# A change to a kernel

A Trainium2 kernel in raw Bass. Each change is traced through the code before it is run; then its result is given, and at the end why.

## The inputs

From the reference program:

~~~python
D_MODEL = 1024
BATCH = 1
SEQ = 512
DEPTH = 1
ATTN_HEADS = 8
ATTN_HEAD_DIM = 64
ATTN_WIDTH = ATTN_HEADS * ATTN_HEAD_DIM
IDX_HEADS = 8
IDX_DIM = 64
TOPK_MAX = 256
Q_BLOCK = 128
REL_BUCKETS = 32
REL_MAX_DISTANCE = 128
RWKV_HEADS = 8
RWKV_HEAD_DIM = 64
RWKV_WIDTH = RWKV_HEADS * RWKV_HEAD_DIM
DECAY_LORA = 64
AAA_LORA = 64
GATE_LORA = 160
FFN_HIDDEN = ((8 * D_MODEL + 3 * 256 - 1) // (3 * 256)) * 256
RMS_EPS = 1e-6
GN_EPS = 64e-5
ATTN_SPLITS = (ATTN_WIDTH, ATTN_WIDTH, ATTN_WIDTH, IDX_HEADS * IDX_DIM, IDX_DIM, IDX_HEADS)
RWKV_SPLITS = (RWKV_WIDTH, RWKV_WIDTH, RWKV_WIDTH, DECAY_LORA, AAA_LORA, GATE_LORA)
ATTN_IN = sum(ATTN_SPLITS)
RWKV_IN = sum(RWKV_SPLITS)
GATE_IN = 2 * D_MODEL
IN_WIDTH = ATTN_IN + RWKV_IN + GATE_IN
_first_inputs = first_inputs
_narrow_inputs = first_inputs
CHUNK = 64
D_RNN = 1280
RNN_HEADS = 20
RNN_HEAD_DIM = D_RNN // RNN_HEADS
CONV_WIDTH = 4
LRU_C = 8.0
D_SGU = 1024
SGU_GROUPS = 8
SGU_BLOCK = 128
N_BRANCH = 2
def setup_inputs(seed=0):
    out = dict(first_inputs(seed))
    for name, value in second_inputs(seed + 1).items():
        if name != "x":
            out[name + "_2"] = value
    for name, value in third_inputs(seed + 2).items():
        if name != "x":
            out[name + "_3"] = value
    return out
def setup_inputs(seed=0):
    import zlib
    import numpy as np
    out = dict(_drawn_inputs(seed))
    spreads = {}
    factors = {'norm_mix_g_2': 2.677,
     'lru_lambda_2': 82.104,
     'a_log_3': 2.977,
     'g_norm_mlp_3': 2.869,
     'conv_w_2': 26.448,
     'conv_b_2': 55.36,
     'lru_w_a_2': 29.344,
     'lru_b_a_2': 64.0,
     'lru_w_x_2': 25.672,
     'lru_b_x_2': 64.0,
     'w_branch_a_2': 8.0}
    for name, (base, spread) in spreads.items():
        noise = np.random.default_rng([zlib.crc32(name.encode()), seed]).standard_normal(out[name].shape)
        drawn = base * np.exp(spread * noise) if base else spread * noise
        out[name] = __import__('jax').numpy.asarray(drawn.astype(out[name].dtype))
    for name, factor in factors.items():
        out[name] = (out[name] * factor).astype(out[name].dtype)
    return out
~~~

## The kernel

This version passes the check below. Parts that the changes do not touch are left out, as marked.

~~~python
from contextlib import ExitStack
import numpy as np
import concourse.bass as bass
from concourse import mybir
F32 = mybir.dt.float32
F32R = mybir.dt.float32r
ALU = mybir.AluOpType
ACT = mybir.ActivationFunctionType
P = 128
T = 512
NT = T // P
D = 1024
DC = D // P
HD = 64
# ... lines 15 to 33 left out
EARLY_2, EARLY_M, EARLY_L = 8, 5, 8
# ... lines 35 to 93 left out
    def up(self, sem):
        self.made[sem.name] = self.made.get(sem.name, 0) + 1
        return 1
    def own(self, sem):
        return self.made[sem.name]
    def next(self, sem, k=1):
        self.seen[sem.name] = self.seen.get(sem.name, 0) + k
        return self.seen[sem.name]
def program(nc, a, out):
    ctx = ExitStack()
    with ctx:
# ... lines 105 to 122 left out
        work = ctx.enter_context(nc.sbuf_tensor("work", [P, NW * T], F32))
# ... lines 124 to 126 left out
        bank = [ctx.enter_context(nc.psum_tensor(f"bank{i}", [P, T], F32)) for i in range(8)]
        sems = {}
        def S(name):
            if name not in sems:
                sems[name] = ctx.enter_context(nc.semaphore(name))
            return sems[name]
        psum_for = {"act": S("psum_for_act"), "dve": S("psum_for_dve"),
                    "act_beside": S("beside_for_act"), "dve_beside": S("beside_for_dve")}
# ... lines 135 to 137 left out
        def W(i, n=1):
            if i >= NW:
                g, k = divmod(i - NW, DC)
                return (x_raw if g else xh_plain)[:, k:k + n, :].rearrange("p c t -> p (c t)")
            return work[:, i * T:(i + n) * T]
# ... lines 143 to 167 left out
        def feed_forward(up, n_up, down, parts):
            ups = [(up, n_up * sum(parts[:p]), n_up * k, DC) for p, k in enumerate(parts)]
            downs = [(f"{down}_{p}", 0, DC, k) for p, k in enumerate(parts)]
            return [ups[0]] + [x for p in range(1, len(parts)) for x in (ups[p], downs[p - 1])] + [downs[-1]]
        AHEAD_M, AHEAD_L, IN_GDN, FIRST_D = 16, 16, (16, 16), 12
# ... lines 173 to 177 left out
        stream += [("w_in_m", 0, 18, DC), ("w_gates3", 0, EARLY_M, DC), ("w_in_l", 0, 16, DC),
                   ("w_gates3", EARLY_M, EARLY_L, DC), ("w_in_d", 0, FIRST_D, DC),
                   ("w_gates3", EARLY_M + EARLY_L, IN_GDN[0] // DC, DC), ("w_in_d", FIRST_D, 16 - FIRST_D, DC),
                   ("w_gates3", EARLY_M + EARLY_L + IN_GDN[0] // DC,
                    24 - EARLY_M - EARLY_L - IN_GDN[0] // DC, DC), ("w_merge3", 0, 16, 0),
                   ("w_out3", 0, DC, DC)]
        stream += feed_forward("w_up3", 1, "w_down3", PARTS2)
        total_slabs = sum(x[2] for x in stream)
# ... lines 186 to 210 left out
        entries = {
            "in_a": (32, "mix1", list(range(40, 48)), list(range(48, 56)), (56, 57, 58)),
            "up1_0": (0, "ffn1", list(range(32, 40)), [50, 51, 52, 53, 54, 55, 60, 61], (48, 49, 58)),
            "in_b": (0, "mix2", list(range(24, 32)), list(range(32, 40)), (40, 41, 42)),
            "up2_0": (0, "ffn2", list(range(37, 45)), [24, 25, 26, 27, 28, 45, 46, 47], (48, 49, 58)),
            "in_m": (0, None, list(range(40, 48)), list(range(48, 56)), (56, 57, 58)),
            "up3_0": (0, "ffn3", list(range(26, 34)), list(range(40, 48)), (48, 49, 50)),
# ... lines 218 to 223 stand in the diff
        def in_attention(g):
            n = AFTER_ATTENTION * DC
            return n * (g + 1) // (8 * NT) - n * g // (8 * NT)
        KEYS, SQUARES, RK, LOW_RANK = 8, 4, 0, (12, 61, 30)
        UV_AHEAD = 2
# ... lines 229 to 241 left out
        VALUES = (60, 61, 16, 17)
# ... lines 243 to 248 left out
        def _(pe):
# ... lines 250 to 254 left out
            def hand(b, who):
                handed[who] += 1
                last[b] = (evac_by[who], handed[who])
                return 1
            def mark(stage):
                handed_at[stage] = dict(handed)
            def product(b, weights, moving, start, stop):
                wh, wl = weights
                mh, ml = moving
                first = pe.matmul(bank[b][:, :], wh, mh, start=start, stop=False)
                pe.matmul(bank[b][:, :], wh, ml, start=False, stop=False)
                end = pe.matmul(bank[b][:, :], wl, mh, start=False, stop=stop)
                return first, end
            def dense(stage, n_slabs, kc, moving, whos, ready):
# ... lines 269 to 273 left out
                def some(i, count, first):
                    for j in range(count):
                        slot = (base + j) % RING
                        pe.wait_ge(S("slab_split"), i * RING + (base + j + 1))
                        if first:
# ... lines 279 to 304 left out
            early = [0]
            early_blocks = [None]
            def early_gates(products):
                for _ in range(products):
                    t, k = divmod(early[0], DC)
                    b = t % 4
                    if k == 0:
                        slot = slabs[0] % RING
                        slabs[0] += 1
                        pe.wait_ge(S("slab_split"), slabs[0])
                        if last[b]:
                            pe.wait_ge(*last[b])
                        early_blocks[0] = slot
                    slot, at = early_blocks[0], slice(k * P, (k + 1) * P)
                    one, ins = product(b, (slab_high[:, slot, at], slab_low[:, slot, at]), (xh[:, k, :], xl[:, k, :]),
                                       k == 0, k == DC - 1)
                    if k == 0:
                        one.then_inc(begun, 1)
                    if k == DC - 1:
                        ins.then_inc(S("gate_done"), 1)
                        last[b] = (S("gate_out"), t + 1)
                    early[0] += 1
            def merge(name, nb, high, low, n_tiles):
                layout = merge_slabs[name]
                mark(name)
                for j in range(DC):
                    at, left, c = -1, 0, 0
                    for g, width in enumerate(n_tiles):
# ... lines 333 to 351 left out
                        ins.then_inc(psum_for["dve"], hand(b, "dve"))
            def merge_1(low):
                mark("w_merge1")
                base, slots = handed["dve"], {}
                for j, g in MERGE_1:
# ... lines 357 to 372 left out
                    ins.then_inc(psum_for["dve"], hand(b, "dve"))
                    last[b] = (evac_by["dve"], base + 2 * j + g + 1)
            def sum_tiles(tiles, b, who, lhsT, ready=None):
# ... lines 376 to 381 left out
                ins.then_inc(psum_for[who], hand(b, who))
                return last[b]
            def turn(parts, b, who, row=0):
                if last[b]:
                    pe.wait_ge(*last[b])
                for in_, at in parts:
                    m, f = in_.shape[0], in_.shape[-1]
                    ins = pe.transpose(bank[b][0:f, at:at + m], in_, ident[row:row + m, row:row + m])
                ins.then_inc(psum_for[who], hand(b, who))
                return last[b]
            def norm(stage):
                sum_tiles([W(entries[stage][4][0])], 4, "act", ones, S("squares_ready"))
            def entry(stage):
                high, low = entries[stage][2:4]
                mark(f"{stage}_entry")
                for j in range(RING):
# ... lines 398 to 412 left out
                    ins.then_inc(psum_for["dve"], hand(j, "dve"))
# ... lines 414 to 422 left out
            def turn_start(x, first):
                pe.wait_ge(S("inverse_start"), n.next(S("inverse_start")))
                waits = []
                for hf in range(2):
                    if last[first + hf]:
                        pe.wait_ge(*last[first + hf])
                    for q in range(4):
                        for r in (slice(0, HD), slice(HD, P)):
                            h = 4 * hf + q
                            ins = pe.matmul(bank[first + hf][r, q * HD:(q + 1) * HD],
                                            W(x + 1)[r, h * HD:(h + 1) * HD], ident[r, r], start=True, stop=True)
                    ins.then_inc(psum_for["act"], hand(first + hf, "act"))
                    waits.append([last[first + hf]])
                return waits
            def merge_levels(x, tt, am, off, waits, beside):
# ... lines 438 to 442 left out
                for lv in range(1, 7):
# ... lines 444 to 446 left out
                    for hf in halves:
# ... lines 448 to 462 left out
                        ins.then_inc(psum_for["act"], hand(4 + hf, "act"))
# ... lines 464 to 466 left out
                    for hf in halves:
                        pe.wait_ge(*products[hf])
                        if lv == 6:
# ... lines 470 to 473 left out
                            ins.then_inc(psum_for["dve"], hand(4 + hf, "dve"))
                            waits[hf].append(last[4 + hf])
                            continue
                        for b, lhs, rhs in ((6 + hf, xT, tt), (4 + hf, tt, xT)):
# ... lines 478 to 483 left out
                            ins.then_inc(psum_for["dve"], hand(b, "dve"))
                            waits[hf].append(last[b])
                return waits[0] + waits[1]
            def whole_inverse(waits, fresh):
                for w in waits:
                    pe.wait_ge(*w)
                pe.wait_ge(S("inverse_whole"), n.next(S("inverse_whole"), 2))
                if fresh:
                    pe.wait_ge(S("inverse_zero"), n.next(S("inverse_zero")))
# ... lines 493 to 497 left out
            def slab_alone(b):
# ... lines 499 to 507 left out
                ins.then_inc(psum_for["act"], hand(b, "act"))
            def bias_table():
                pe.wait_ge(S("const_ready"), n.next(S("const_ready"), 16))
                pe.wait_ge(S("bias_loads"), n.next(S("bias_loads"), 32))
                for b, (at, w) in ((6, (0, T)), (7, (T, P))):
                    if last[b]:
                        pe.wait_ge(*last[b])
                    pe.matmul(bank[b][0:8, 0:w], W(61)[0:BUCKETS, 0:8],
                              work[0:BUCKETS, 59 * T + at:59 * T + at + w], start=True, stop=True)\
                        .then_inc(psum_for["act"], hand(b, "act"))
            def flips(heads):
                for h in heads:
                    pe.wait_ge(*last[6 + h % 2])
                    pe.matmul(bank[6 + h % 2][:, :], C("flip"), W(40 + h), start=True, stop=True)\
                        .then_inc(psum_for["act"], hand(6 + h % 2, "act"))
            def index_score(i, h):
                r = slice(HD * (h % 2), HD * (h % 2) + HD)
                pe.wait_ge(*last[4 + h % 2])
                pe.matmul(bank[4 + h % 2][:, 0:(i + 1) * P], W(12 + h // 2)[r, i * P:(i + 1) * P],
                          W(30 + h % 2)[r, 0:(i + 1) * P], start=True, stop=True)\
                    .then_inc(psum_for["act"], hand(4 + h % 2, "act"))
# ... lines 529 to 531 left out
            def logits(g):
# ... lines 533 to 536 left out
                pe.matmul(bank[4 + g % 2][:, 0:(i + 1) * P], W(h // 2)[r, i * P:(i + 1) * P], W(4 + h // 2)[r,
                    0:(i + 1) * P], start=True, stop=True)\
                    .then_inc(psum_for["dve"], hand(4 + g % 2, "dve"))
# ... lines 540 to 585 left out
            def rates(c):
                s = slice(c * P, (c + 1) * P)
                for e in range(2):
# ... lines 589 to 591 left out
                    pe.matmul(bank[b][:, :], W(LOW_RANK[0])[r, s], W(28)[r, :], start=True, stop=True)\
                        .then_inc(psum_for["act_beside"], hand(b, "act_beside"))
# ... lines 594 to 615 left out
            for c in range(4):
# ... lines 617 to 620 left out
                pe.matmul(bank[c][:, :], W(LOW_RANK[2])[0:32, s], W(31)[0:32, :], start=False, stop=True)\
                    .then_inc(psum_for["act"], hand(c, "act"))
# ... lines 623 to 629 left out
            def masked_products(ch, heads):
                cs = slice(ch * P, (ch + 1) * P)
                for h in heads:
# ... lines 633 to 637 left out
                    pe.matmul(bank[b][:, 2 * P:4 * P], W(12 + h // 2)[r, cs], rhs, start=True, stop=True)\
                        .then_inc(psum_for["dve_beside"], hand(b, "dve_beside"))
                if 7 in heads:
                    mark(f"products{ch}")
            def turn_operands(ch):
                cs = slice(ch * P, (ch + 1) * P)
                turned_at[ch] = [turn([(W(src + c)[:, cs], c * P) for c in range(4)], b, "act_beside")
                                 for src, b in ((8, 0), (12, 1), (24, 2))]
            def right_side(ch):
# ... lines 647 to 657 left out
                for c, par in pairs:
# ... lines 659 to 661 left out
                    if c == 3:
                        ins.then_inc(psum_for["dve_beside"], hand(par, "dve_beside"))
            def inverse_times(ch):
# ... lines 665 to 669 left out
                for h in range(8):
                    hs = slice(h * HD, (h + 1) * HD)
                    ins = pe.matmul(bank[2][:, hs], W(WHOLE[ch % 2], 2)[:, h * P:(h + 1) * P], W(57)[:, hs],
                                    start=True, stop=True)
                ins.then_inc(psum_for["act_beside"], hand(2, "act_beside"))
            def outputs(ch):
# ... lines 676 to 683 left out
                for c, par in pairs:
                    ins = pe.matmul(at(c, par), W(30)[:, cols(c, par)],
                                    W(PRODUCTS[ch % 2] + 2 * c + par)[:, 3 * P:4 * P], start=False, stop=(c == 3))
                    if c == 3:
                        ins.then_inc(psum_for["act_beside"], hand(par, "act_beside"))
            def state(ch):
# ... lines 690 to 696 left out
                ins.then_inc(psum_for["dve_beside"], hand(3, "dve_beside"))
            masked_products(0, range(8))
            start_at = turn_start(LEVEL_X[0], 6)
            for ch in range(NT):
                def beside(lv, ch=ch):
# ... lines 702 to 717 left out
            for c in range(4):
                if last[4 + c % 2]:
                    pe.wait_ge(*last[4 + c % 2])
                pe.matmul(bank[4 + c % 2][:, :], pair, W(58 + c), start=True, stop=True)\
                    .then_inc(psum_for["dve"], hand(4 + c % 2, "dve"))
# ... lines 723 to 743 left out
            for c in range(RC):
                for w, b in ((51, 4), (56, 5)):
                    if last[b]:
                        pe.wait_ge(*last[b])
                    pe.matmul(bank[b][:, :], W(w, 5)[:, c * P:(c + 1) * P], W(21 + c), start=True, stop=True)\
                        .then_inc(psum_for["act"], hand(b, "act"))
# ... lines 750 to 758 left out
            def mixed(groups):
                for g in groups:
# ... lines 761 to 765 left out
                    ins.then_inc(psum_for["dve"], hand(b, "dve"))
# ... lines 767 to 796 left out
            def decay_row(h):
                if last[5]:
                    pe.wait_ge(*last[5])
                pe.matmul(bank[5][:, :], C("sel", h * P, P)[0:4, :], W(22)[0:4, :], start=True, stop=True)\
                    .then_inc(psum_for["dve"], hand(5, "dve"))
            def scores(h, blocks):
                for s in blocks:
                    if last[6 + s % 2]:
                        pe.wait_ge(*last[6 + s % 2])
                    pe.matmul(bank[6 + s % 2][:, s * P:T], W(4 + h)[:, s * P:(s + 1) * P], W(h)[:, s * P:T],
                        start=True, stop=True)\
                        .then_inc(psum_for["dve"], hand(6 + s % 2, "dve"))
            def floor_row(h):
                pe.wait_ge(*last[6])
                pe.matmul(bank[6][:, :], C("sel", h * P, P)[0:4, :], W(24)[0:4, :], start=True, stop=True)\
                    .then_inc(psum_for["act"], hand(6, "act"))
                mark(f"floor{h}")
            def sums(h):
                pe.wait_ge(S("weights_ready"), n.next(S("weights_ready")))
                for lhs, b, who in ((ones, 5, "act"), (None, 4, "dve")):
# ... lines 817 to 821 left out
                    ins.then_inc(psum_for[who], hand(b, who))
# ... lines 823 to 841 left out
            for c in range(4):
                if last[4 + c % 2]:
                    pe.wait_ge(*last[4 + c % 2])
                pe.matmul(bank[4 + c % 2][:, :], W(40)[64:80, c * P:(c + 1) * P], W(16)[64:80, :], start=True,
                    stop=True)\
                    .then_inc(psum_for["act"], hand(4 + c % 2, "act"))
# ... lines 848 to 851 left out
            def weighted_values(h):
# ... lines 853 to 859 left out
                ins.then_inc(psum_for["act"], hand(6, "act"))
            def squares_sum(h):
# ... lines 862 to 864 left out
                pe.matmul(bank[7][:, :], ones, W(42 + h % 2), start=True, stop=True)\
                    .then_inc(psum_for["act"], hand(7, "act"))
            weights_at = {}
            lvl = 0
            for i, (h, half) in enumerate(GLA_STEPS):
# ... lines 870 to 873 left out
                early_gates(IN_GLA + (half < 2))
# ... lines 875 to 891 left out
                ins.then_inc(psum_for["dve"], hand(b, "dve"))
# ... lines 893 to 903 left out
            turn([(W(ROW)[32:36, t * P:(t + 1) * P], 4 * t) for t in range(NT)], 5, "dve", row=32)
# ... lines 905 to 908 left out
            for hf in range(2):
                for c in range(4):
                    sum_tiles([W(4 * hf + c)], 4 + c, "act", ones, S("qk_square"))
                early_gates(IN_GDN[0] // 2)
            dense("in_d_rest", 16 - FIRST_D, DC, xnk, ["act"], None)
            mark("gdn_slabs_done")
            pe.wait_ge(S("kq_ready"), n.next(S("kq_ready")))
            pe.wait_ge(S("values_scaled"), n.next(S("values_scaled")))
            for t in range(NT):
# ... lines 918 to 944 stand in the diff
                if ch:
                    pe.wait_ge(*state)
                    if last[4]:
                        pe.wait_ge(*last[4])
                    for h in range(4):
                        ins = pe.matmul(bank[4][:, hs[h]], W(8 + h)[:, cs], W(41)[:, hs[h]], start=True, stop=True)
                    ins.then_inc(psum_for["dve"], hand(4, "dve"))
                    early_gates(STATE_GATES[ch][0])
                    pe.wait_ge(*last[4])
                if last[5]:
                    pe.wait_ge(*last[5])
                for h in range(4):
                    ins = pe.matmul(bank[5][:, hs[h]], W(22 + ch)[:, hs[h]], W(39 if ch else VALUES[0])[:, hs[h]],
                                    start=True, stop=True)
                ins.then_inc(psum_for["act"], hand(5, "act"))
                early_gates(STATE_GATES[ch][1])
                if last[6]:
                    pe.wait_ge(*last[6])
                if ch:
                    for h in range(4):
                        pe.matmul(bank[6][:, hs[h]], W(41)[:, hs[h]], W(30 + h)[:, cs], start=(h == 0), stop=False)
                pe.wait_ge(*last[5])
                if ch < NT - 1:
                    if last[7]:
                        pe.wait_ge(*last[7])
                    for h in range(4):
                        ins = pe.matmul(bank[7][:, hs[h]], W(18 + ch)[:, hs[h]], W(40)[:, hs[h]], start=True, stop=True)
                    ins.then_inc(psum_for["dve"], hand(7, "dve"))
                    state = last[7]
                for h in range(4):
                    ins = pe.matmul(bank[6][:, hs[h]], W(40)[:, hs[h]], mats[:, h, ch, 1, :],
                                    start=(ch == 0 and h == 0), stop=(h == 3))
                ins.then_inc(psum_for["act"], hand(6, "act"))
                early_gates(STATE_GATES[ch][2])
            for c in range(4):
                sum_tiles([W(43 + 2 * c)], 4 + c, "act", ones, S("y_square"))
            early_gates(56 * DC - early[0])
# ... lines 982 to 1038 left out
        def _(act):
# ... lines 1040 to 1043 left out
            def high_part(s, i=0):
                slot = s % RING
                act.wait_ge(landed[slot], i * 16 + 16 * (s // RING + 1))
                act.copy(slab_high[:, slot, :], slab[:, slot, :]).then_inc(S("slab_high"), 1)
# ... lines 1048 to 1059 left out
            def steps_of(stage, n_slabs, body=None, peel=False):
# ... lines 1061 to 1069 left out
                first = 1 if peel else 0
# ... lines 1071 to 1081 left out
            early = [0, 0]
            HELD_BACK = (14, 15)
            def send_gate():
# ... lines 1085 to 1091 left out
                act.copy(staging[:, s, :], bank[t % 4][:, :]).then_inc(S("gate_out"), 1)
# ... lines 1093 to 1095 left out
            def send_gates(products, until=None):
                ready = early[1] // DC
                early[1] += products
                while early[0] < (ready if until is None else until):
                    send_gate()
# ... lines 1101 to 1104 left out
            def copy_tiles(stage, total, dst, fn=None):
                base = tiles(stage)
                def evacuate(i, b):
                    act.wait_ge(psum_for["act"], i * RING + (base + b + 1))
                    if fn is None:
                        act.copy(dyn(dst, i * RING + b), bank[b][:, :]).then_inc(evac, 1)
# ... lines 1111 to 1116 left out
            def x_tile(stage, c, sem, value):
# ... lines 1118 to 1129 left out
                if high:
                    act.wait_ge(S("raw_gained"), n.next(S("raw_gained")))
                    act.copy(WR(high[c]), W(low[c])).then_inc(S("raw_high"), n.up(S("raw_high")))
# ... lines 1133 to 1139 left out
            def norm(stage):
# ... lines 1141 to 1159 left out
                if entries[stage][2]:
                    for c in range(DC):
                        act.wait_ge(S("xn_raw"), n.next(S("xn_raw")))
                        act.copy(xh[:, c, :], x_raw[:, c, :]).then_inc(S("xn_high"), n.up(S("xn_high")))
# ... lines 1164 to 1219 left out
            def x_high(c):
                _, _, high, low, _ = entries["in_a"]
                act.wait_ge(S("raw_gained"), n.next(S("raw_gained")))
                act.copy(WR(high[c]), W(low[c])).then_inc(S("raw_high"), n.up(S("raw_high")))
# ... lines 1224 to 1244 left out
            def bias_table():
                for o, b, w in ((W(57), 6, T), (W(58), 7, P)):
                    act.wait_ge(psum_for["act"], n.next(psum_for["act"]))
                    act.copy(o[0:8, 0:w], bank[b][0:8, 0:w]).then_inc(evac, n.up(evac))
# ... lines 1249 to 1257 left out
            for p in range(A_ALONE, A_SLABS):
                high_turn()
                act.wait_ge(psum_for["act"], n.next(psum_for["act"]))
                act.copy(W(A_TILES[p]), bank[p % RING][:, :]).then_inc(evac, n.up(evac))
# ... lines 1262 to 1285 left out
                if p in A_FLIPS:
                    for e in range(2):
                        act.wait_ge(psum_for["act"], n.next(psum_for["act"]))
                        act.copy(W(40 + 2 * A_FLIPS.index(p) + e), bank[6 + e][:, :]).then_inc(evac, n.up(evac))
# ... lines 1290 to 1377 left out
            def pack_blocks(sources, packed, heads):
                for k, at in enumerate(sources):
                    o = W(packed).rearrange("p (h t) -> p h t", t=HD)[:, k * heads:(k + 1) * heads, :]
                    act.copy(o[0:HD], at[0:HD, :, 0:HD]).then_inc(S("blocks_packed"), n.up(S("blocks_packed")))
                    act.copy(o[HD:P], at[HD:P, :, HD:P]).then_inc(S("blocks_packed"), n.up(S("blocks_packed")))
            two = lambda hf: slice(hf * 256, (hf + 1) * 256)
            def start_copies(x, first):
                for hf in range(2):
                    act.wait_ge(psum_for["act"], n.next(psum_for["act"]))
                    act.copy(W(x)[:, two(hf)], bank[first + hf][:, 0:256]).then_inc(evac, n.up(evac))
# ... lines 1388 to 1392 left out
            def whole_copies(xT, whole):
                for r in (slice(0, HD), slice(HD, P)):
                    act.copy(whole[r, :, r], W(xT).rearrange("p (h t) -> p h t", t=HD)[r])\
                        .then_inc(S("inverse_whole"), n.up(S("inverse_whole")))
            eight = lambda i: W(i, 2).rearrange("p (h t) -> p h t", h=8)
# ... lines 1398 to 1547 left out
            def token_values(groups):
                for k in groups:
                    act.wait_ge(psum_for["act"], n.next(psum_for["act"]))
                    act.copy(W(37 + k), bank[V_BANKS[k % 4]][:, :]).then_inc(evac, n.up(evac))
# ... lines 1552 to 1589 left out
            for t in range(18 - RING):
# ... lines 1591 to 1594 left out
                act.copy(W(12 + t if t < 6 else t - 6), bank[t % RING][:, :]).then_inc(evac, 1)
# ... lines 1596 to 1612 left out
            act.copy(SM(100, 16), bank[4][:, 0:16]).then_inc(evac, n.up(evac))
            act.wait_ge(evac, n.own(evac))
            for t in range(NT):
                act.wait_ge(psum_for["act"], n.next(psum_for["act"]))
                act.copy(W(25 + t), bank[4 + t % 2][:, :]).then_inc(evac, n.up(evac))
# ... lines 1618 to 1628 left out
            def floor_copy(h):
                act.wait_ge(psum_for["act"], n.next(psum_for["act"]))
                act.copy(W(FLOOR[h % 2]), bank[6][:, :]).then_inc(evac, n.up(evac))
# ... lines 1632 to 1692 left out
            for t in range(NT):
                act.wait_ge(psum_for["act"], n.next(psum_for["act"]))
                act.copy(W(22 + t), bank[6 + t % 2][:, :]).then_inc(evac, n.up(evac))
# ... lines 1696 to 1701 left out
            def head_square(h):
                act.wait_ge(psum_for["act"], n.next(psum_for["act"]))
                act.copy(W(37 + h), bank[7][:, :]).then_inc(evac, n.up(evac))
# ... lines 1705 to 1736 left out
            for t in range(FIRST_D):
# ... lines 1738 to 1742 left out
                act.copy(W(t), bank[t % RING][:, :]).then_inc(evac, 1)
# ... lines 1744 to 1757 left out
            for hf in range(2):
# ... lines 1759 to 1761 left out
                send_gates(0, 32 + EARLY_M + EARLY_L + (hf + 1) * IN_GDN[0] // (2 * DC))
# ... lines 1763 to 1773 left out
            for t in range(16 - FIRST_D):
# ... lines 1775 to 1777 left out
                act.copy(W(FIRST_D + t), bank[t % RING][:, :]).then_inc(evac, 1)
# ... lines 1779 to 1783 left out
            act.wait_ge(evac, n.own(evac))
            for t in range(NT):
                act.wait_ge(psum_for["act"], n.next(psum_for["act"]))
                act.copy(W(VALUES[t]), bank[4 + t % 2][:, :]).then_inc(evac, n.up(evac))
# ... lines 1788 to 1810 stand in the diff
                if ch < NT - 1:
                    high_ahead()
                act.wait_ge(evac, n.own(evac))
                act.wait_ge(psum_for["act"], n.next(psum_for["act"]))
                act.copy(W3(4, 4)[:, :, ch * P:(ch + 1) * P], bank[6][:, :].rearrange("p (c t) -> p c t", c=4))\
# ... lines 1816 to 1820 left out
                send_gates(IN_STATE)
# ... lines 1822 to 1831 left out
            send_gates(0, 56)
# ... lines 1833 to 1835 left out
        def _(dve):
# ... lines 1837 to 1962 left out
            def squared_up(stage, p, k):
                first = 0
                if stage in entries:
                    squared_entry(stage)
                    first = RING
# ... lines 1968 to 1980 left out
            def gated_up(stage, p, k):
                first = 0
                if stage in entries:
                    gated_entry(stage)
                    first = 2
# ... lines 1986 to 2010 left out
            def merge(name, nb, sg, out_at, tmp):
# ... lines 2012 to 2016 left out
                for j in range(DC):
                    dve.wait_ge(S("sigmoids_ready"), n.next(S("sigmoids_ready")))
                    for g in range(nb):
                        first = name == "w_merge1"
                        dve.wait_ge(psum_for["dve"], base + (MERGE_1.index((j, g)) if first else nb * j + g) + 1)
# ... lines 2022 to 2033 left out
            def inverse_start(sources, xT, heads):
                o = W(xT).rearrange("p (h t) -> p h t", t=HD)
                for k, at in enumerate(sources):
                    for e in range(2):
                        r = slice(e * HD, (e + 1) * HD)
                        lv = C("block_level", 0, HD)[r].unsqueeze(1).broadcast_to([HD, heads, HD])
                        dve.tensor_tensor(o[r, k * heads:(k + 1) * heads, :], at[r, :, r], lv, ALU.mult)\
                            .then_inc(chain, n.up(chain))
                dve.wait_ge(chain, n.own(chain))
                dve.tensor_tensor(o, C("block_ident").unsqueeze(1).broadcast_to([P, 8, HD]), o, ALU.subtract)\
                    .then_inc(S("inverse_start"), n.up(S("inverse_start")))
                dve.wait_ge(S("inverse_start"), n.own(S("inverse_start")))
            two_of = lambda hf: slice(hf * 256, (hf + 1) * 256)
            def level_update(x):
                for hf in range(2):
                    for t, b in ((x, 6 + hf), (x + 1, 4 + hf)):
                        dve.wait_ge(psum_for["dve"], n.next(psum_for["dve"]))
                        dve.tensor_tensor(W(t)[:, two_of(hf)], W(t)[:, two_of(hf)], bank[b][:, 0:256], ALU.subtract)\
                            .then_inc(evac, n.up(evac))
            def coupling_block(whole):
                for hf in range(2):
                    dve.wait_ge(psum_for["dve"], n.next(psum_for["dve"]))
                    dve.tensor_scalar(whole[0:HD, 4 * hf:4 * hf + 4, HD:P],
                                      bank[4 + hf][0:HD, 0:256].rearrange("p (h t) -> p h t", h=4), -1.0, None,
                                      ALU.mult).then_inc(evac, n.up(evac))
# ... lines 2059 to 2169 left out
            def decay_scan(c):
                dve.wait_ge(evac_by["act_beside"], 2 * c + 1)
                for t in range(NT):
                    cs = slice(t * P, (t + 1) * P)
# ... lines 2174 to 2223 left out
            eight = lambda i: W(i, 2).rearrange("p (h t) -> p h t", h=8)
# ... lines 2225 to 2475 left out
            for t in range(NT):
                cs = slice(t * P, (t + 1) * P)
# ... lines 2478 to 2552 left out
            def row_differences():
                dve.wait_ge(S("decays_back"), n.next(S("decays_back"), 16))
                dve.wait_ge(evac, n.own(evac))
                for h in range(4):
                    dve.tensor_tensor(v3(46 + h), v3(42 + h)[:, :, 127:128].broadcast_to([P, NT, P]), v3(42 + h),
                        ALU.subtract)\
                        .then_inc(chain, n.up(chain))
                    for ch in range(NT):
                        cs = slice(ch * P, (ch + 1) * P)
                        sig = S("b_rows") if (h, ch) == (3, 3) else chain
                        dve.tensor_scalar(W(38 + h)[:, cs], W(42 + h)[:, cs], SM(100 + 4 * ch + h), 0.0, ALU.subtract,
# ... lines 2564 to 2578 left out
            kq = W(0, 8).rearrange("p (h n s t) -> p h n s t", h=4, n=NT, s=2)
# ... lines 2580 to 2588 left out
            for h in range(4):
                sig = S("kq_ready") if h == 3 else chain
                dve.tensor_copy(kq[:, h, :, 1, :], v3(18 + h)).then_inc(chain, n.up(chain))
                dve.tensor_tensor(kq[:, h, :, 0, :], v3(22 + h), v3(BETAS + h), ALU.mult).then_inc(sig, n.up(sig))
            dve.wait_ge(S("kq_ready"), n.own(S("kq_ready")))
            mats = W(42, 8).rearrange("p (h n s t) -> p h n s t", h=4, n=NT, s=2)
            m2 = C("strict", 0, 2 * P).rearrange("p (s t) -> p s t", s=2)
# ... lines 2596 to 2601 left out
            for h in range(4):
                dve.tensor_tensor(v3(8 + h), kq[:, h, :, 0, :], v3(42 + h), ALU.mult).then_inc(chain, n.up(chain))
                dve.tensor_tensor(W(30 + h), W(18 + h), W(42 + h), ALU.mult).then_inc(chain, n.up(chain))
                dve.tensor_tensor(W(34 + h), W(22 + h), W(46 + h), ALU.mult).then_inc(chain, n.up(chain))
            dve.tensor_copy(SM(120, 16).rearrange("p (h n) -> p h n", h=4), W(42,
# ... lines 2607 to 2632 stand in the diff
                    dve.tensor_tensor(W(39), W(VALUES[ch]), bank[4][:, :], ALU.subtract).then_inc(evac, n.up(evac))
                    dve.wait_ge(evac, n.own(evac))
                if ch < NT - 1:
                    dve.wait_ge(psum_for["dve"], n.next(psum_for["dve"]))
                    if ch == 0:
                        dve.tensor_copy(W(41), bank[7][:, :]).then_inc(evac, n.up(evac))
                        dve.wait_ge(evac, n.own(evac))
                    else:
                        for h in range(4):
                            hs = slice(h * P, (h + 1) * P)
                            sig = evac if h == 3 else chain
                            dve.scalar_tensor_tensor(W(41)[:, hs], W(41)[:, hs], SM(120 + 4 * h + ch), bank[7][:,
                                hs], ALU.mult, ALU.add)\
# ... lines 2646 to 2663 left out
        def _(pool):
# ... lines 2665 to 2667 left out
            eight = lambda i: W(i, 2).rearrange("p (h t) -> p h t", h=8)
            def low_parts(n_slabs):
                s0 = done[0]
                n_slabs = min(n_slabs, total_slabs - s0)
                whole, rest = divmod(n_slabs, RING)
                def some(i, count):
                    for j in range(count):
                        slot = (s0 + j) % RING
                        pool.wait_ge(S("slab_high"), i * RING + (s0 + j + 1))
                        for q in range(4):
                            at = slice(q * SLAB * P // 4, (q + 1) * SLAB * P // 4)
                            low = pool.tensor_tensor(slab_low[:, slot, at], slab[:, slot, at],
                                                     plain(slab_high[:, slot, at]), ALU.subtract)
                            if q == 3:
                                low.then_inc(S("slab_split"), 1)
                if whole:
                    with pool.Fori(0, whole) as i:
                        some(i, RING)
                if rest:
                    some(whole, rest)
                done[0] += n_slabs
            def masked_levels(packed, blocks, am, whole, fresh, fill):
                o = lambda i: W(i).rearrange("p (h t) -> p h t", t=HD)
                pool.wait_ge(S("blocks_packed"), n.next(S("blocks_packed"), blocks))
                for lv in range(1, 7):
                    if lv >= 3:
                        pool.wait_ge(S("level_begun"), n.next(S("level_begun"), 2 if lv == 3 else 1))
                    if lv < 6:
                        pool.tensor_tensor(o(am(lv)), o(packed), C("block_level", lv * HD, HD).unsqueeze(1)
                                           .broadcast_to([P, 8, HD]), ALU.mult)\
                            .then_inc(S("level_masked"), n.up(S("level_masked")))
                    if lv == 2 and fresh:
                        pool.wait_ge(S("level_masked"), n.own(S("level_masked")))
                        pool.memset(whole[HD:P, :, 0:HD], 0.0).then_inc(S("inverse_zero"), n.up(S("inverse_zero")))
                        pool.wait_ge(S("inverse_zero"), n.own(S("inverse_zero")))
                    gate_lows(fill)
                pool.wait_ge(S("level_begun"), n.next(S("level_begun")))
# ... lines 2705 to 2710 left out
            early = [0, 0, 0]
# ... lines 2712 to 2749 left out
            low_parts(AFTER_ATTENTION - early[0])
            early = [AFTER_ATTENTION] + [AFTER_ATTENTION * DC] * 2
            low_parts(16 - AFTER_ATTENTION - LOOK)
            early = [16] + [16 * DC] * 2
            for ch in range(NT):
                masked_levels(PACKED[ch % 2], 2, lambda lv: 54 + lv % 2, eight(WHOLE[ch % 2]), ch < 2, 0)
            low_parts(16 - early[0] + LOOK)
            low_parts(8 + DC + 2 * FFN1 + DC * len(PARTS1))
            low_parts(12)
# ... lines 2759 to 2767 left out
            low_parts(2 * RC + EARLY_2 - 10)
# ... lines 2769 to 2771 left out
            low_parts(4)
# ... lines 2773 to 2775 left out
                .then_inc(S("sgu_ready"), n.up(S("sgu_ready")))
            pool.wait_ge(S("sgu_ready"), n.own(S("sgu_ready")))
            low_parts(16 - EARLY_2 + 10 + 24 + DC + FFN2 + DC * len(PARTS2))
            low_parts(18 + EARLY_M)
# ... lines 2780 to 2790 stand in the diff
    if width < P:
        blocks = np.concatenate([blocks, np.zeros((blocks.shape[0], P, P - width), np.float32)], axis=2)
    return blocks.transpose(1, 0, 2).reshape(P, -1)
def _slabs(tiles, per):
# ... lines 2795 to 2799 left out
def _parts(w, parts):
    rows = [P * sum(parts[:p]) for p in range(len(parts) + 1)]
# ... lines 2802 to 2804 left out
def _merge(branches, layout):
    out = []
    for j in range(DC):
        t = np.concatenate([_tile(b, slice(j * P, (j + 1) * P)) for b in branches], axis=1)
        at = np.cumsum([0] + layout) * P
        out.append(np.concatenate([_filled(t[:, at[q]:at[q + 1]]) for q in range(len(layout))], axis=1))
# ... lines 2811 to 2919 left out
~~~

## The check

Each version is built for the chip and then run in the instruction-level simulator with its race detector on. The run must end, and the outputs must be finite and agree with the reference within bounds. A version can fail by a data race, a semaphore race, a deadlock, NaN or inf, wrong values, a read of memory that it has not written, or a refusal by the build. The simulator fills memory that was never written with NaN and refuses most reads of bytes that still belong to an earlier tile. The race detector takes semaphore waits and drains, with what follows from them, as order. Queue order serves between TensorE's matmuls and transposes, except in the row-tile case below; on another engine it does not order a compute instruction's write after an earlier compute instruction's read, whatever the distance. It also counts as data races, when nothing orders them, two engines on one PSUM bank and 32-partition quadrant, reads included; two matmuls from different row tiles of one tiling mode into one bank and quadrant; and two Pool instructions in which different Q7 cores both read or both write the same 16 partitions, the cores being counted from each operand's start partition. A wait on an engine's compute instruction covers its earlier compute instructions. Most reads of SBUF or PSUM bytes last written under another tensor's name are refused, padding included.

## Change 1, to the kernel above

~~~diff
--- before.py
+++ after.py
@@ -218,6 +218,7 @@
             "end": (0, None, None, None, (48, 49, 50)),
         }
         TWICE = (59, 60, 61)
+        GDN_X, GDN_PACKED = (26, 34), (29, 36)
         STATE_GATES = [(0, 8, 0), (4, 4, 0), (4, 4, 0), (3, 2, 3)]
         IN_MLSTM, IN_GLA, IN_LEVEL, IN_STATE = 6, 1, 0, 8
         AFTER_ATTENTION = 13
@@ -918,27 +919,40 @@
                 cs = slice(t * P, (t + 1) * P)
                 tokens = turn([(W(26 + c)[:, cs], c * P) for c in range(4)], 4 + t % 2, "act")
             kq = W(0, 8).rearrange("p (h n s t) -> p h n s t", h=4, n=NT, s=2)
-            for h in range(4):
-                for ch in range(NT):
-                    m = h * NT + ch
-                    b = 6 + m % 2
-                    if last[b]:
-                        pe.wait_ge(*last[b])
-                    pe.matmul(bank[b][:, 0:2 * P], W(22 + h)[:, ch * P:(ch + 1) * P], kq[:, h,
-                        ch].rearrange("p s t -> p (s t)"), start=True, stop=True)\
-                        .then_inc(psum_for["dve"], hand(b, "dve"))
+            def key_product(ch, h, b):
+                if last[b]:
+                    pe.wait_ge(*last[b])
+                pe.matmul(bank[b][:, 0:2 * P], W(22 + h)[:, ch * P:(ch + 1) * P],
+                          kq[:, h, ch].rearrange("p s t -> p (s t)"), start=True, stop=True)\
+                    .then_inc(psum_for["dve"], hand(b, "dve"))
+            def turn_keys(t, b):
+                cs = slice(t * P, (t + 1) * P)
+                return turn([(W(34 + c)[:, cs], c * P) for c in range(4)], b, "act")
+            for ch in range(2):
+                for h in range(4):
+                    key_product(ch, h, 6 + h % 2)
                     early_gates(1)
-                if h == 0:
+                if ch == 0:
                     pe.wait_ge(S("operands_ready"), n.next(S("operands_ready")))
-                cs = slice(h * P, (h + 1) * P)
-                tokens = turn([(W(34 + c)[:, cs], c * P) for c in range(4)], 4 + h % 2, "act")
+                turn_keys(ch, 4 + ch)
             mats = W(42, 8).rearrange("p (h n s t) -> p h n s t", h=4, n=NT, s=2)
-            for c0 in range(0, NT, 2):
-                begun_at = turn_start(26, 4)
-                whole_inverse(merge_levels(26, 28, lambda lv: 38 + lv % 2,
-                                           lambda h, c0=c0: mats[0:HD, h % 4, c0 + h // 4, 0, HD:P], begun_at,
-                                           lambda lv: early_gates(IN_LEVEL)), True)
-            pe.wait_ge(*tokens)
+            beside_bank = [(early[0] // DC + k) % 4 for k in (1, 2)]
+            tokens = []
+            def key_work(lv):
+                if lv <= 4:
+                    for e in range(2):
+                        key_product(2 + (lv - 1) // 2, 2 * ((lv - 1) % 2) + e, beside_bank[e])
+                    early_gates(2)
+                else:
+                    tokens.append(turn_keys(lv - 3, beside_bank[lv - 5]))
+            def levels(c0, start_at, beside):
+                return merge_levels(GDN_X[c0 // 2], 28, lambda lv: 38 + lv % 2,
+                                    lambda h: mats[0:HD, h % 4, c0 + h // 4, 0, HD:P], start_at, beside)
+            first = levels(0, turn_start(GDN_X[0], 4), key_work)
+            second = levels(2, turn_start(GDN_X[1], 6), lambda lv: None)
+            whole_inverse(first, True)
+            whole_inverse(second, True)
+            pe.wait_ge(*tokens[-1])
             for ch in range(NT):
                 cs = slice(ch * P, (ch + 1) * P)
                 hs = [slice(h * P, (h + 1) * P) for h in range(4)]
@@ -1788,23 +1802,31 @@
             act.activation(W(12, 4), W(12, 4), ACT.Silu).then_inc(chain, n.up(chain))
             act.wait_ge(chain, n.own(chain))
             early[1] = (32 + EARLY_M + EARLY_L) * DC + sum(IN_GDN)
-            for t in range(NT):
-                if t % 2:
-                    send_gates(0, 32 + EARLY_M + EARLY_L + (IN_GDN[0] + (t + 1) // 2 * DC) // DC)
+            gates_sent = 32 + EARLY_M + EARLY_L + IN_GDN[0] // DC
+            def token_keys(t, b):
                 act.wait_ge(psum_for["act"], n.next(psum_for["act"]))
-                act.copy(W(18 + t), bank[4 + t % 2][:, :]).then_inc(evac, n.up(evac))
-            act.wait_ge(evac, n.own(evac))
+                act.copy(W(18 + t), bank[b][:, :]).then_inc(evac, n.up(evac))
+            token_keys(0, 4)
+            send_gates(0, gates_sent + 1)
+            token_keys(1, 5)
+            beside_bank = [(gates_sent + 1 + k) % 4 for k in (1, 2)]
             mats = W(42, 8).rearrange("p (h n s t) -> p h n s t", h=4, n=NT, s=2)
-            for c0 in range(0, NT, 2):
-                if c0 == 0:
-                    act.wait_ge(S("mats_ready"), n.next(S("mats_ready")))
-                pack_blocks([mats[:, :, ch, 0, :] for ch in (c0, c0 + 1)], 29, 4)
-                start_copies(26, 4)
+            def start_levels(k):
+                act.wait_ge(S("mats_ready"), n.next(S("mats_ready")))
+                pack_blocks([mats[:, :, ch, 0, :] for ch in (2 * k, 2 * k + 1)], GDN_PACKED[k], 4)
+                start_copies(GDN_X[k], 4 + 2 * k)
+            start_levels(0)
+            for k in range(2):
                 for lv in range(1, 7):
                     level_copies(lv, 28)
-                    if lv == 6:
-                        whole_copies(27, eight(22 + c0))
-                    send_gates(IN_LEVEL)
+                    if k == 0 and lv == 4:
+                        send_gates(0, gates_sent + 2)
+                    if k == 0 and lv >= 5:
+                        token_keys(lv - 3, beside_bank[lv - 5])
+                if k == 0:
+                    start_levels(1)
+                whole_copies(GDN_X[k] + 1, eight(22 + 2 * k))
+            act.wait_ge(evac, n.own(evac))
             for ch in range(NT):
                 act.wait_ge(psum_for["act"], n.next(psum_for["act"]))
                 act.copy(W(40), bank[5][:, :]).then_inc(evac, n.up(evac))
@@ -2607,26 +2629,32 @@
                 4).rearrange("p (h n t) -> p h n t", h=4, n=NT)[:, :, :, 127])\
                 .then_inc(S("operands_ready"), n.up(S("operands_ready")))
             dve.wait_ge(S("operands_ready"), n.own(S("operands_ready")))
-            for h in range(4):
-                for ch in range(NT):
-                    m = h * NT + ch
-                    dve.wait_ge(psum_for["dve"], n.next(psum_for["dve"]))
-                    dve.tensor_tensor(mats[:, h, ch], bank[6 + m % 2][:, 0:2 * P].rearrange("p (s t) -> p s t", s=2),
-                        m2, ALU.mult)\
-                        .then_inc(evac, n.up(evac))
-                    dve.wait_ge(evac, n.own(evac))
-                    sig = S("mats_ready") if m == 4 * NT - 1 else chain
-                    dve.tensor_tensor(mats[:, h, ch], mats[:, h, ch], W(38 + h)[:,
-                        ch * P:(ch + 1) * P].unsqueeze(1).broadcast_to([P, 2, P]), ALU.mult)\
-                        .then_inc(sig, n.up(sig))
-            for c0 in range(0, NT, 2):
-                if c0:
-                    dve.wait_ge(S("inverse_whole"), 2 * (NT + 1))
-                inverse_start([mats[:, :, ch, 0, :] for ch in (c0, c0 + 1)], 27, 4)
+            def key_matrix(ch, h, b):
+                dve.wait_ge(psum_for["dve"], n.next(psum_for["dve"]))
+                dve.tensor_tensor(mats[:, h, ch], bank[b][:, 0:2 * P].rearrange("p (s t) -> p s t", s=2), m2, ALU.mult)\
+                    .then_inc(evac, n.up(evac))
+                dve.wait_ge(evac, n.own(evac))
+                sig = S("mats_ready") if ch % 2 and h == 3 else chain
+                dve.tensor_tensor(mats[:, h, ch], mats[:, h, ch], W(38 + h)[:, ch * P:(ch + 1) * P]
+                                  .unsqueeze(1).broadcast_to([P, 2, P]), ALU.mult).then_inc(sig, n.up(sig))
+            def start_levels(k):
+                dve.wait_ge(S("mats_ready"), n.own(S("mats_ready")))
+                inverse_start([mats[:, :, ch, 0, :] for ch in (2 * k, 2 * k + 1)], GDN_X[k] + 1, 4)
+            for ch in range(2):
+                for h in range(4):
+                    key_matrix(ch, h, 6 + h % 2)
+            start_levels(0)
+            gates_sent = 32 + EARLY_M + EARLY_L + IN_GDN[0] // DC
+            for k in range(2):
                 for lv in range(1, 6):
-                    level_update(26)
+                    if k == 0 and lv <= 4:
+                        for e in range(2):
+                            key_matrix(2 + (lv - 1) // 2, 2 * ((lv - 1) % 2) + e, (gates_sent + 2 + e) % 4)
+                    level_update(GDN_X[k])
+                if k == 0:
+                    start_levels(1)
                 dve.wait_ge(evac, n.own(evac))
-                coupling_block(eight(22 + c0))
+                coupling_block(eight(22 + 2 * k))
             for ch in range(NT):
                 if ch:
                     dve.wait_ge(psum_for["dve"], n.next(psum_for["dve"]))
@@ -2780,11 +2808,11 @@
             pool.wait_ge(S("h_ready"), n.next(S("h_ready"), 4))
             pool.dma_start(W(40)[64:80, :], a["gla_lr"]).then_inc(S("gla_load"), 16)
             low_parts(16 + EARLY_L + 16)
-            low_parts(sum(IN_GDN) // DC)
+            low_parts(sum(IN_GDN) // DC - 1)
             early = [0, 0, 0]
-            for c0 in range(0, NT, 2):
-                masked_levels(29, 4, lambda lv: 38 + lv % 2, eight(22 + c0), True, IN_LEVEL)
-            low_parts(24 - EARLY_M - EARLY_L - sum(IN_GDN) // DC - early[0])
+            for k in range(2):
+                masked_levels(GDN_PACKED[k], 4, lambda lv: 38 + lv % 2, eight(22 + 2 * k), True, IN_LEVEL)
+            low_parts(24 - EARLY_M - EARLY_L - sum(IN_GDN) // DC + 1)
             low_parts(16 + DC + FFN2 + DC * len(PARTS2))
 def _tile(w, cols, width=P):
     blocks = w[:, cols].reshape(-1, P, width)
~~~

### Trace

1. Hunks in order.
 - Constants: `GDN_X, GDN_PACKED = (26, 34), (29, 36)`.
 - PE: chunks 0 and 1 of the key products come first on banks 6/7. Chunks 2 and 3 and two turns move into `key_work`, beside the first inverse, on `beside_bank`. The second inverse starts in banks 6/7 with x at W(34), W(35).
 - ACT: `token_keys` is split, two of them inside levels 5 and 6. Packing goes to W(29), then W(36). `mats_ready` is waited on twice.
 - DVE: `key_matrix` for chunks 2 and 3 moves into levels 1 to 4. `start_levels(1)` follows level 5 of the first inverse.
 - Pool: one slab fewer is split before the levels and one more after. The mask tiles stay `38 + lv % 2`.

2. Do the three engines agree on the beside banks? `gates_sent` = 32+5+8+16//8 = 47. On PE, two gates in the q/k part and eight products in the new loop bring `early[0] // DC` to 48, if the earlier stages reach 45, as ACT's `early[1] = (32 + EARLY_M + EARLY_L) * DC + sum(IN_GDN)` assumes. PE: (48+1)%4 = 1 and 2. ACT: (47+1+k)%4 = 1 and 2. DVE: (47+2+e)%4 = 1 and 2. Gate 48 runs in bank 0. They agree.

3. Do the hand-offs on those banks count correctly? `key_product` waits on `last[b]`, and `hand(b, "dve")` records the next evacuation. At level 1 PE issues (2,0) to bank 1 and (2,1) to bank 2. At level 2 come (2,2) and (2,3), at level 3 (3,0) and (3,1), at level 4 (3,2) and (3,3). DVE's formula `2 + (lv - 1) // 2, 2 * ((lv - 1) % 2) + e` gives the same pairs. The turns at levels 5 and 6 go to banks 1 and 2 for t = 2 and 3, and ACT reads them after `level_copies(lv, 28)`. Where `beside(lv)` is called inside `merge_levels` is left out, so the exact interleaving with level products is not visible.

4. `mats_ready`: `sig = S("mats_ready") if ch % 2 and h == 3 else chain` fires at (1,3) and (3,3), so twice. ACT waits with `n.next` once per `start_levels`, for 1 and 2. DVE waits on its own count. The counts match.

5. Operands that are still live now that the matrices are unfinished when the first levels run. `key_matrix` reads `W(38 + h)[:, ch * P:(ch + 1) * P]`, the decay factors, held in the tiles `W(38 + h)` that `row_differences` writes for h = 0..3. So W(38) to W(41) are needed through (3,3), at DVE's level 4 of the first inverse.

6. Who writes W(38) and W(39) meanwhile? Pool runs `masked_levels(GDN_PACKED[k], 4, lambda lv: 38 + lv % 2, ...)`. Its level 1 writes `o(am(1))` = W(39), all 512 columns, and its level 2 writes W(38). The wait in front is `pool.wait_ge(S("blocks_packed"), n.next(S("blocks_packed"), blocks))`, four increments from ACT's `pack_blocks`. For k = 0 that packing waits only for `mats_ready` = 1, which is after (1,3). Levels 1 and 2 have no further wait, since `level_begun` is asked for only from `lv >= 3`.

7. Does anything order DVE's read for (2,1) before Pool's write of W(39)? DVE's (2,1) read covers W(39) columns 256 to 383. It comes after `mats_ready` = 1, after `inverse_start`, and after PE's key product into bank 2. Pool's write needs ACT's four copies only. Neither waits for the other. The Trainium skill's overview page says the engines run in parallel and synchronise only through semaphores, so these are unordered accesses to the same bytes. In the earlier version every matrix was complete before the packing, so `mats_ready` separated them; that separation has been removed.

8. The same collision continues. (2,0) reads W(38) columns 256 to 383 against Pool's level 2 write. (3,0) and (3,1) read columns 384 to 511 of W(38) and W(39) at level 3, after Pool has been free to write masks there. The factors for chunks 2 and 3, heads 0 and 1, would then be masked blocks, so the values also go wrong.

9. W(34) and W(35). `turn_keys(3)` runs at level 6 and reads W(34+c) for c = 0..3. DVE's `start_levels(1)` writes W(35) through `inverse_start(..., GDN_X[k] + 1, 4)` after level 5's `level_update` and `mats_ready` = 2. Those waits cover PE's level 5 products, not a turn issued in level 6. Nothing printed makes DVE wait for that turn, so a second unordered read and write appears. W(36), by contrast, closes: ACT packs it after `token_keys(3, ...)`, which waits for the turn.

10. Pool slabs. Before the levels `low_parts(sum(IN_GDN) // DC - 1)` splits 3 slabs. PE's `early_gates(2)` in `key_work(1)` opens t = 48, waiting at `pe.wait_ge(S("slab_split"), slabs[0])`. Unless Pool is a slab ahead, it splits that slab in `low_parts(24 - EARLY_M - EARLY_L - sum(IN_GDN) // DC + 1)`, 24-5-8-4+1 = 8, after both `masked_levels` calls. Those need `level_begun` from later levels. Does `gate_lows(fill)` with `IN_LEVEL` = 0 split it? Its body is left out. If it does nothing at 0, and Pool is not a slab ahead, PE and Pool wait on each other.

11. Which comes first? In `key_work(1)` both `key_product` calls precede `early_gates(2)`, so DVE can perform (2,0) and (2,1) even if PE then stops. Pool's level 1 and 2 masks need nothing from that gate either. The W(39) and W(38) conflict is therefore reached before any hang shows itself.

12. Weighing: the unordered pair on W(39), Pool's level 1 mask against DVE's decay read for chunk 2, head 1, rests on printed lines and holds on every schedule. The W(35) pair is a later one. The slab wait points to a hang but rests on an unseen helper and comes after the first conflict. Wrong values would follow from the same overlap. The forecast is that the race detector reports a data race first.

Verdict before the run: it fails with a data race (chance of passing: 4 in 100).

### Result

The version failed with a data race.

~~~text
RaceCondition: Single-core race (core 0)
WRITE(work) without proper synchronization with prior op READ(work) which is PE instruction #10231, but this WRITE is only synchronized with PE instructions through #10198.
Prior Instruction I-11408 :  PE Matmult wait:S[evac_by_act]>=392 out=[dt.float32@bank1_set:[[512, 128], [1, 256]]] in=[dt.float32@work_set+512:[[31744, 128], [1, 256]], dt.float32@work_set+11520:[[31744, 128], [1, 128]]] start_tensor_calc=True stop_tensor_calc=True tile_size=(128, 128) tile_position=(0, 0)  update:S[psum_for_dve]++1
Current Instruction I-25194 :  PL Memset wait:S[level_masked]>=22 out=[dt.float32@work_set+2042880:[[31744, 64], [128, 8], [1, 64]]] mode=Const constant=0  update:S[inverse_zero]++1
~~~

## Trying a fix

Offset 2042880 is 64 × 31744 + 22 × 512: Pool's memset clears the lower block of `eight(22)`, W(22) and W(23). PE instruction #10231 reads `kq` at 512 and W(22) at 11520, key product (2,0) in bank 1. Change 1 moved chunks 2 and 3 into `key_work`, so keys of heads 0 and 1 stay live through level 3, while `if lv == 2 and fresh` waits only for masks. The memset must follow those products: `level_begun`, asked for at level 6, likely covers them. Steps 6 to 9 found the same slip elsewhere: masks on W(38), W(39), and W(35) before turn 3. W(20), W(21) are free until ACT's level 5 copies; W(40), W(41) after `mats_ready` = 2. Moving tiles keeps the overlap; waiting would remove it.

~~~diff
--- before.py
+++ after.py
@@ -219,5 +219,5 @@
         }
         TWICE = (59, 60, 61)
-        GDN_X, GDN_PACKED = (26, 34), (29, 36)
+        GDN_X, GDN_PACKED, GDN_MASKS = (26, 40), (29, 36), (20, 38)
         STATE_GATES = [(0, 8, 0), (4, 4, 0), (4, 4, 0), (3, 2, 3)]
         IN_MLSTM, IN_GLA, IN_LEVEL, IN_STATE = 6, 1, 0, 8
@@ -947,5 +947,5 @@
                     tokens.append(turn_keys(lv - 3, beside_bank[lv - 5]))
             def levels(c0, start_at, beside):
-                return merge_levels(GDN_X[c0 // 2], 28, lambda lv: 38 + lv % 2,
+                return merge_levels(GDN_X[c0 // 2], 28, lambda lv: GDN_MASKS[c0 // 2] + lv % 2,
                                     lambda h: mats[0:HD, h % 4, c0 + h // 4, 0, HD:P], start_at, beside)
             first = levels(0, turn_start(GDN_X[0], 4), key_work)
@@ -2725,5 +2725,5 @@
                                            .broadcast_to([P, 8, HD]), ALU.mult)\
                             .then_inc(S("level_masked"), n.up(S("level_masked")))
-                    if lv == 2 and fresh:
+                    if lv == 6 and fresh:
                         pool.wait_ge(S("level_masked"), n.own(S("level_masked")))
                         pool.memset(whole[HD:P, :, 0:HD], 0.0).then_inc(S("inverse_zero"), n.up(S("inverse_zero")))
@@ -2812,5 +2812,5 @@
             early = [0, 0, 0]
             for k in range(2):
-                masked_levels(GDN_PACKED[k], 4, lambda lv: 38 + lv % 2, eight(22 + 2 * k), True, IN_LEVEL)
+                masked_levels(GDN_PACKED[k], 4, lambda lv: GDN_MASKS[k] + lv % 2, eight(22 + 2 * k), True, IN_LEVEL)
             low_parts(24 - EARLY_M - EARLY_L - sum(IN_GDN) // DC + 1)
             low_parts(16 + DC + FFN2 + DC * len(PARTS2))
~~~

The memset now follows the last key products, and PE still waits for `inverse_zero` before using the whole inverse. The first masks leave the decay factors alone and are read before `token_keys` writes W(20) and W(21); the second x no longer meets the turned keys. Risks are the unseen place of `beside(lv)` and `level_begun`, the later memset in the shared helper, and the slab count of step 10, which likely relies on Pool's lookahead. A pass is more likely than not. Chance of passing: 77 in 100.

The patched version passed the check.

The passing run confirms that the four edits together close the race; each alone is untested, and the patched version was not run on a chip. It cures the fault by order and tiles. The memset at level 6 leans on left-out lines that raise `level_begun`; it gives up the early zeroing, also for the RWKV inverses and the second GDN inverse, which did not need it. A memset after the final `level_begun` wait should also serve, on the same left-out lines (not run).

## Why change 1 failed

The rule that decides the case is on the Trainium skill's overview page: engines are ordered only by semaphores. Before the change, `mats_ready` fired once, after DVE had evacuated all 16 key products, so both memsets of these inverses, behind `blocks_packed`, came after PE's last key product. With a first count after chunk 1, that count covers only eight of the 16 products. A chip could therefore zero keys still to be read (not run).

The trace in hindsight. The trace reached a data race by a different pair. Steps 6 and 7 found the right hole, Pool starting after `mats_ready` = 1, but never followed the printed `pool.memset` into W(22).

Step 6's "Levels 1 and 2 have no further wait" is too broad: it holds for the two mask writes against other engines, but level 2's memset waits on `level_masked`, though only Pool's own. Step 12 ranks "the unordered pair on W(39)" first; the message names PE's read of W(22).

The W(39) and W(38) overlaps stand in the printed lines. That the W(39) pair "holds on every schedule" as an unordered one, and step 7's "Neither waits for the other", are not shown: both lean on where the left-out lines of `merge_levels` call `beside(lv)`. If PE waits for Pool's level 1 mask before that call, DVE's read comes after Pool's write, and the fault there is wrong values instead of a race.

The patched version has neither those overlaps nor step 9's W(35) pair, and no run tested either alone. Steps 3, 9 and 10 lean on left-out lines. The patched version keeps step 10's slab counts and ends, so that hang is settled as absent.

To carry over. When reads are moved past a semaphore that used to follow all of them, list every write released by that semaphore's earlier count, on every engine, memsets of result tiles included, and compare their tiles with the operands of the moved instructions.
